# A change to a kernel

A Trainium2 kernel in raw Bass. Each change is traced through the code before it is run; then its result is given, and at the end why.

## The inputs

From the reference program:

~~~python
D_MODEL = 2048
BATCH = 1
SEQ = 256
DEPTH = 2
EXPAND = 2
D_INNER = EXPAND * D_MODEL
PLE_DIM = 256
N_MIXERS = 2
POOL_WINDOWS = (2, 4, 8, 16)
N_POOL_GROUPS = len(POOL_WINDOWS)
POOL_GROUP_DIM = D_INNER // N_POOL_GROUPS
LRU_HEADS = 16
LRU_BLOCK = D_INNER // LRU_HEADS
CONV_WIDTH = 4
LRU_C = 8.0
RMS_EPS = 1e-6
N_POOL_LAYERS = (DEPTH + 1) // 2
N_LRU_LAYERS = DEPTH // 2
MLA_HEADS = 8
MLA_NOPE = 128
MLA_ROPE = 64
MLA_QK = MLA_NOPE + MLA_ROPE
MLA_V = 128
MLA_Q_RANK = 512
MLA_KV_RANK = 512
MLA_WIDTH = MLA_HEADS * MLA_V
ROPE_THETA = 10000.0
Q_BLOCK = 128
SGU_GROUPS = 8
SGU_CHUNK = 128
SGU_WIDTH = 1024
SGU_GROUP_DIM = SGU_WIDTH // SGU_GROUPS
GLA_HEADS = 4
GLA_DK = 128
GLA_DV = 256
GLA_GATE_RANK = 16
GLA_TAU = 16.0
GLA_CHUNK = 128
GLA_WIDTH = GLA_HEADS * GLA_DV
N_BRANCH = 3
BRANCH_WIDTH = 1024
EPS = 1e-6
IN_COLS = sum(IN_SIZES)
IN_SPLITS = tuple(int(c) for c in np.cumsum(IN_SIZES)[:-1])
_drawn_inputs = setup_inputs
def setup_inputs(seed=0):
    out = dict(first_inputs(seed))
    for name, value in second_inputs(seed + 1).items():
        if name != "x":
            out[name + "_2"] = value
    return out
def setup_inputs(seed=0):
    import zlib
    import numpy as np
    out = dict(_drawn_inputs(seed))
    spreads = {}
    factors = {'conv_b': 3.203,
     'lru_ba': 8.0,
     'lru_bx': 8.0,
     'g_ple_in': 3.72,
     'norm_g_2': 8.0,
     'mla_cq_norm_2': 8.0,
     'mla_ckv_norm_2': 8.0,
     'mla_w_uq_2': 3.654,
     'mla_q_norm_2': 8.0,
     'mla_k_norm_2': 8.0,
     'sgu_v_norm_2': 8.0,
     'sgu_b_s_2': 8.0,
     'gla_w_a2_2': 5.455,
     'gla_b_a_2': 8.0,
     'gla_o_norm_2': 8.0}
    for name, (base, spread) in spreads.items():
        noise = np.random.default_rng([zlib.crc32(name.encode()), seed]).standard_normal(out[name].shape)
        drawn = base * np.exp(spread * noise) if base else spread * noise
        out[name] = __import__('jax').numpy.asarray(drawn.astype(out[name].dtype))
    for name, factor in factors.items():
        out[name] = (out[name] * factor).astype(out[name].dtype)
    return out
~~~

## The kernel

This version passes the check below. Parts that the changes do not touch are left out, as marked.

~~~python
from contextlib import ExitStack
import numpy as np
import concourse.bass as bass
from concourse import mybir
P = 128
HALF = P // 2
T = 256
D = 2048
DI = 4096
ND = D // P
NI = DI // P
PLE = 256
NP_ = PLE // P
UNIT_TILES = 8
UNIT = UNIT_TILES * P
SLOTS = 4
LOOKAHEAD = SLOTS - 1
BANKS = 4
# ... lines 19 to 25 stand in the diff
ALL_BANKS = 7
WIDE_BANKS = (2, 3, 5, 6)
NEXT_BANKS = (0, 1, 4, 2, 3, 5, 6)
EPS = 1e-6
POOL_WINDOWS = (2, 4, 8, 16)
PAD = 16
TAPS = 4
HEADS = 16
A_HEADS, NOPE, ROPE, RANK = 8, 128, 64, 512
# ... lines 35 to 47 left out
        self.depth, self.operand = depth, operand
class Stage:
    def __init__(self, name, products, turns, readers):
        self.name, self.products, self.turns, self.readers = name, products, turns, readers
# ... lines 52 to 57 left out
        self.units = tile // UNIT_TILES
# ... lines 59 to 63 left out
        self.fed = name in FED
# ... lines 65 to 80 left out
    def link(self, eng, ins):
        ins.then_inc(self.sem, 1)
        self.steps += 1
        eng.wait_ge(self.sem, self.steps)
# ... lines 85 to 117 left out
def build(nc, weights, x_in, p_in, channels, inv_counts, tables, positions, w_a2, w_s, b_s, x_scratch,
          out):
    with ExitStack() as ctx:
        def sb(name, shape, dt=F32, into=ctx):
            return into.enter_context(nc.sbuf_tensor(name, shape, dt))
        def sem(name):
            return ctx.enter_context(nc.semaphore(name))
        raw = sb("raw", [P, SLOTS, UNIT])
        w_hi = sb("w_hi", [P, SLOTS, UNIT], F32R)
# ... lines 127 to 139 left out
        ones_col, eps_col, eps4_col, eps128_col = (power[:, 2:3], power[:, 3:4], power[:, 1:2],
# ... lines 141 to 153 left out
        def place(name, at, shape, dt=F32):
            with ExitStack() as over:
                if at:
                    sb(f"under_{name}", [P, int(at * 256)], F32, over)
                return sb(name, shape, dt, over)[:]
# ... lines 159 to 165 stand in the diff
        latent = place("latent", 32, [P, 8, 2 * T], F32R)
        pos_int = place("pos_int", 96, [P, T], mybir.dt.int32)
        gqk, g_v = place("gqk", 0, [P, 8, T]), place("g_v", 8, [P, 2, 1024])
        g_x, g_e = place("g_x", 16, [P, 4, T]), place("g_e", 20, [P, 4, T])
        g_d = [place("g_d0", 16, [P, 4, T]), place("g_d1", 20, [P, 4, T])]
        b_cum, g_q = place("b_cum", 24, [P, 4, T]), place("g_q", 28, [P, 4, T])
        wa2 = place("wa2", 56, [P, 512])
        g_o, g_a = place("g_o", 96, [P, 8, T]), place("g_a", 104, [P, 3, P])
        g_sq, g_rstd = place("g_sq", 105.5, [P, 2, T]), place("g_rstd", 107.5, [P, T])
        ka = place("ka", 112.5, [P, T])
# ... lines 176 to 194 left out
        ms_bank = ctx.enter_context(nc.psum_tensor("ms_bank", [P, 2 * T], F32))
        pm = ctx.enter_context(nc.psum_tensor("pm", [P, 3, 2 * T], F32))
        raw_in = [sem(f"raw_in{s}") for s in range(SLOTS)]
        hi_done, lo_done, pe_mark = sem("hi_done"), sem("lo_done"), sem("pe_mark")
        dve_read, act_read = sem("dve_read"), sem("act_read")
        act_ready, res_ready = sem("act_ready"), sem("res_ready")
        pool_done, tile_split = sem("pool_done"), sem("tile_split")
# ... lines 202 to 207 left out
        ms_ready, root_ready, rstd_ready = (sem("ms_ready"),
                                                      sem("root_ready"), sem("rstd_ready"))
        sq_used, sq_ahead, sq_last, sq_summed, scaled = sem("sq_used"), sem("sq_ahead"), sem("sq_last"), sem("sq_summed"), sem("scaled")
        lru_root, lru_p, lru_at, lru_m, lru_b, lru_y = (
            sem("lru_root"), sem("lru_p"), sem("lru_at"), sem("lru_m"), sem("lru_b"),
# ... lines 213 to 241 left out
        def stage(name, products, turns, signals, count=None, readers=None):
# ... lines 243 to 249 left out
        for layer in range(2):
# ... lines 251 to 255 left out
            else:
                stage("conv", [Product(ND, from_xs) for _ in range(4)], NI // 4, "t q p")
                lru = []
# ... lines 259 to 261 left out
                stage("lru", lru, HEADS // 4, "t q p", count=NI,
                      readers="AAAADD" * 4)
            stage("squared", [Product(NI, from_inner) for _ in range(4)], ND // 4, "p", readers="AAAA")
            stage("plain", [Product(NP_, lambda turn, k: xs[:, ND - NP_ + k, :]) for _ in range(16)], 1, "",
                  readers="AAAD" * 4)
            stage("gate", [Product(ND, from_xs) for _ in range(4)], ND // 4, "t q p")
            stages[-1].counts = {"t": ND, "q": ND, "p": ND - 2}
        for layer in (2, 3):
# ... lines 270 to 292 left out
        unit0 = bank0 = mark0 = 0
# ... lines 294 to 309 left out
        norms = {}
# ... lines 311 to 340 left out
        READ = {"D": dve_read, "A": act_read}
        def read_of(s, i, j):
            e = s.readers[j]
            return READ[e], i * s.readers.count(e) + (s.read0[e] + s.readers[:j + 1].count(e))
# ... lines 345 to 386 left out
        def _(sp):
            def load(n, slot):
                if n >= n_units:
                    return
                wait(sp, lo_done, n - SLOTS + 1)
                sp.dma_start(raw[:, slot, :], weights[n]).then_inc(raw_in[slot], 16)
# ... lines 393 to 397 left out
            def store(i, j0, j1):
                s = stages[-1]
                sp.wait_ge(*read_of(s, i, j1 - 1))
# ... lines 401 to 415 left out
        def _(pe):
            def products(s, i, ready, after, side):
                tile = 0
                for j, p in enumerate(s.products):
                    bank = product_bank(s, i, j)
                    held = occupant(s, i, j)
                    if held is not None:
                        pe.wait_ge(*read_of(*held))
                    k = 0
                    while k < p.depth:
                        u, c = divmod(p.first_tile + k, UNIT_TILES)
                        n = min(p.depth - k, UNIT_TILES - c)
                        slot = (s.unit0 + u) % SLOTS
                        unit = i * s.units + (s.unit0 + u + 1)
                        if c == 0:
                            pe.wait_ge(hi_done, unit)
                        for t in range(n):
                            if ready is not None:
                                ready(j, k + t)
                            w = slice((c + t) * P, (c + t + 1) * P)
# ... lines 436 to 441 stand in the diff
                            pe.wait_ge(lo_done, unit)
                        for t in range(n):
                            w = slice((c + t) * P, (c + t + 1) * P)
                            ins = nc.tensor.matmul(bank, w_lo[:, slot, w], p.operand(i, k + t)[:, 0:T],
                                                   start=False, stop=(k + t == p.depth - 1))
                        ins.then_inc(pe_mark, 1)
# ... lines 448 to 453 stand in the diff
                    if held is not None:
                        pe.wait_ge(*read_of(*held))
                depth, per_unit = s.units * UNIT_TILES // 4, UNIT_TILES // 4
                for u in range(s.units):
                    slot, unit = (s.unit0 + i * s.units + u) % SLOTS, i * s.units + (s.unit0 + u + 1)
                    pe.wait_ge(hi_done, unit)
                    for r in range(per_unit):
                        k, w = u * per_unit + r, slice(r * 2 * T, (r + 1) * 2 * T)
                        x = s.products[0].operand(i, k)
# ... lines 463 to 475 left out
            def mean_square(l, which, source):
                wait(pe, root_ready, norms[l, which])
# ... lines 478 to 481 left out
            def first_turn(s, operand, ready, after_unit):
                for j in range(4):
                    held = occupant(s, 0, j)
                    if held is not None:
                        pe.wait_ge(*read_of(*held))
                width = 8 if s.fed else 4
                for u in range(s.units * width // 4):
                    slot = (s.unit0 + u) % SLOTS
                    tile_of = [divmod(u * UNIT_TILES + c, width) for c in range(UNIT_TILES)]
                    pe.wait_ge(hi_done, s.unit0 + u + 1)
                    for c, (k, j) in enumerate(tile_of):
# ... lines 493 to 497 left out
                        nc.tensor.matmul(bank, w_hi[:, slot, w], operand[:, k, T:2 * T], start=False, stop=False,
                                         skip_group_check=True)
                    pe.wait_ge(lo_done, s.unit0 + u + 1)
# ... lines 501 to 515 left out
            def token_column(source):
                for tb in range(2):
                    ins = nc.tensor.matmul(ms_bank[:, T + tb:T + tb + 1], source[:, tb * P:(tb + 1) * P],
                                           tab[:, TABLE["ident"]][:, 0:1], start=(tb == 0), stop=(tb == 1),
                                           skip_group_check=True)
                ins.then_inc(tok_ready, 1)
            def latent_norms(c):
                yield 16
                pe.wait_ge(tok_read, 2 * c + 1)
                pe.wait_ge(pool_done, ends[c + 2, "latent"]["p"])
# ... lines 526 to 565 left out
            def gla(c):
# ... lines 567 to 571 left out
                pe.wait_ge(rstd_ready, norms[c + 2, "enter"] + 1)
# ... lines 573 to 580 left out
            def gla_results(c):
                for h in range(G_HEADS):
# ... lines 583 to 589 left out
                    if h == 0:
                        yield 23
                        pe.wait_ge(rstd_ready, norms[c + 2, "ckv"] + 1)
                        pe.wait_ge(root_ready, norms[c + 2, "gla0"] + 1)
# ... lines 594 to 610 left out
            def attention_sums(c, r):
                pe.wait_ge(att_qsq, 4 * c + r + 1)
                half = r % 2
                for tb in range(2):
# ... lines 615 to 620 left out
                    for h in range(4):
                        ins = nc.tensor.matmul(pm[:, 2, at + h:at + h + 1], q_sq[:, h, tok],
                                               ones_col, start=False,
                                               stop=(r == 3 and tb == 1 and h == 3),
                                               skip_group_check=True)
# ... lines 626 to 754 left out
        def _(sc):
# ... lines 756 to 784 left out
                def split(u):
                    n_ = s.unit0 + u + LOOKAHEAD
                    split_hi(n_, n_ % SLOTS, used_before(s, u // s.units, u % s.units))
# ... lines 788 to 904 left out
            def attention(c):
# ... lines 906 to 922 left out
                for r in range(2):
                    yield 75 + 2 * r
                    sc.wait_ge(att_spread, 2 * c + r + 1)
                    for b in range(2):
                        at = 4 * r + 2 * b
                        nc.scalar.activation(k_rstd[:, at:at + 2, :].rearrange("p a b -> p (a b)"),
                                             pm[:, b, :], ACT.Copy, scale=float(D)).then_inc(att_krstd, 1)
# ... lines 930 to 953 left out
            for n, s in enumerate(stages):
# ... lines 955 to 1000 left out
                def turn(i):
                    for u in range(s.units):
# ... lines 1003 to 1018 left out
                        for i_, j in events(s, i, u):
# ... lines 1020 to 1030 left out
                            if s.name == "squared":
                                sc.wait_ge(pe_mark, product_end(s, i_, j))
                                wait(sc, pool_done, m + (s.base["p"] - 3))
# ... lines 1034 to 1040 left out
                            if s.name == "latent":
                                sc.wait_ge(*read_of(s, i_, j))
# ... lines 1043 to 1047 left out
                            if s.name == "mix" and j % 2 == 0:
                                slot = (j // 2) % 2
                                sc.wait_ge(*read_of(s, i_, j))
# ... lines 1051 to 1056 left out
                            if s.name in ("silu", "za", "zc", "zb"):
                                sc.wait_ge(*read_of(s, i_, j))
                                wait(sc, pool_done, m + (s.base["p"] - 3))
# ... lines 1060 to 1090 left out
                def tanh_z(i, h, j):
                    z = i * 8 + 2 * h + j
                    sc.wait_ge(*read_of(named[1, "lru"], i, 6 * h + 4 + j))
                    wait(sc, pool_done, z + (named[1, "lru"].base["p"] - 1))
                    nc.scalar.activation(act[:, j, :], act[:, 2 + j, :], ACT.Tanh, scale=0.5)\
                        .then_inc(act_ready, 1)
                def gate_tanh(m):
                    sc.wait_ge(*read_of(s, m // 4, m % 4))
                    nc.scalar.activation(act[:, m % 4, :], val[:, m % 4, :], ACT.Tanh,
                                         scale=0.5).then_inc(act_ready, 1)
                def last_tap(m):
                    sc.wait_ge(*read_of(s, m // 4, m % 4))
# ... lines 1103 to 1126 left out
        def _(ve):
            link = lambda ins: dve_chain.link(ve, ins)
            def split_lo(n, slot):
                if n >= n_units:
                    return
                ve.wait_ge(hi_done, n + 1)
                nc.vector.tensor_tensor(w_lo[:, slot, :], raw[:, slot, :], w_hi[:, slot, :].bitcast(F32),
                                        ALU.subtract).then_inc(lo_done, 1)
            def product(s, i, j):
                ve.wait_ge(pe_mark, product_end(s, i, j))
                return product_bank(s, i, j)
            def norm(l, which, dest):
                q = norms[l, which]
                ve.wait_ge(root_ready, q + 1)
                nc.vector.reciprocal(dest[:, 0:T], rms[:]).then_inc(rstd_ready, 1)
                ve.wait_ge(rstd_ready, q + 1)
            def update(f, chunk):
                k0, k1 = CHUNKS[chunk]
                o_ = o_buf[:, k0:k1, :]
                if f in (2, 4):
                    ve.wait_ge(scaled, (f // 2 - 1) * ND + k1)
                link(nc.vector.tensor_tensor(o_, o_, rstd_r[:, None, :].broadcast_to([P, k1 - k0, T]), ALU.mult))
                nc.vector.tensor_tensor(x_buf[:, k0:k1, :], x_buf[:, k0:k1, :], o_, ALU.add)\
                    .then_inc(x_updated, 1)
            def lows(f, gain, chunk):
                for k in range(*CHUNKS[chunk]):
                    ve.wait_ge(x_hi, f * ND + k + 1)
                    nc.vector.scalar_tensor_tensor(
                        out=xs[:, k, T:2 * T], in0=x_buf[:, k, :], scalar=col(gain, k),
                        in1=xs[:, k, 0:T].bitcast(F32), op0=ALU.mult, op1=ALU.subtract)\
                        .then_inc(xs_ready, 1)
            def fed_turn(s, f, gain):
                def split(u):
                    n_ = s.unit0 + u + LOOKAHEAD
                    split_lo(n_, n_ % SLOTS)
# ... lines 1162 to 1176 left out
                elif f == 5:
                    lows(f, gain, 5)
                    for u in range(7):
                        split(u)
                else:
                    if s.name != "gate":
                        update(f, 0)
                        lows(f, gain, 0)
                        update(f, 1)
# ... lines 1186 to 1196 stand in the diff
                    lows(f, gain, 4)
                    update(f, 5)
                    split(5)
                    split(6)
                    lows(f, gain, 5)
                for u in range(7, 2 * s.units):
# ... lines 1203 to 1208 stand in the diff
                ve.wait_ge(pos_ready, 16)
                ve.wait_ge(tables_in, 16)
                ang, n_ = sq[:], acc_kv[:]
                link(nc.vector.tensor_copy(n_, pos_int[:]))
                link(nc.vector.tensor_scalar(ang, n_, tab[:, TABLE["inv_freq"]], None, ALU.mult))
                magic = 1.5 * 2.0 ** 23
                link(nc.vector.tensor_scalar(n_, ang, 1.0 / (2 * np.pi), magic, ALU.mult, ALU.add))
                link(nc.vector.tensor_scalar(n_, n_, magic, None, ALU.subtract))
# ... lines 1217 to 1230 left out
            def gla_difference(c, n, levels):
                h, half = divmod(n, 2)
                b_ = b_cum[:, h, :]
# ... lines 1234 to 1241 left out
            def gla_select(c, n):
# ... lines 1243 to 1247 left out
                for t in range(3 if half else 4):
                    level = 4 * half + t
# ... lines 1250 to 1264 left out
            def gla(c):
                yield -15
                ve.wait_ge(tok_ready, 2 * c + 1)
                nc.vector.tensor_copy(tok_rstd[:, 0:2], ms_bank[:, T:T + 2]).then_inc(tok_read, 1)
# ... lines 1269 to 1274 left out
                x_, e_ = flat(g_x), flat(g_e)
# ... lines 1276 to 1303 left out
            def gla_results(c):
                for h in range(G_HEADS):
# ... lines 1306 to 1312 left out
                    if h == 0:
                        yield 24
                        ve.wait_ge(tok_ready, 2 * c + 2)
                        nc.vector.tensor_copy(tok_rstd[:, 2:4], ms_bank[:, T:T + 2]).then_inc(tok_read, 1)
            def spatial_gate(c):
# ... lines 1318 to 1320 left out
                nc.vector.tensor_scalar(s_col, s_col, 1.0 / 1024, 4 * EPS, ALU.mult, ALU.add).then_inc(sgu_var, 1)
# ... lines 1322 to 1325 left out
                for g in range(S_GROUPS):
# ... lines 1327 to 1329 left out
                    nc.vector.scalar_tensor_tensor(
# ... lines 1331 to 1333 left out
                        op0=ALU.mult, op1=ALU.add).then_inc(sgu_read, 1)
# ... lines 1335 to 1341 left out
            def softmax_start(c, h):
                g, s_, slot = c * A_HEADS + h, att_s[h % 2], h % 2
# ... lines 1344 to 1361 left out
            def softmax_end(c, h):
                g, p_, slot = c * A_HEADS + h, probs[h % 2], h % 2
# ... lines 1364 to 1368 left out
            def attention(c):
# ... lines 1370 to 1376 left out
                nc.vector.tensor_tensor(q_sq[:, 4:6, :], r1[:], r2[:], ALU.add).then_inc(att_rsq, 1)
# ... lines 1378 to 1418 left out
            nc.vector.memset(mean_d[:], 1.0 / D).then_inc(mean_made, 1)
# ... lines 1420 to 1426 left out
            nc.vector.memset(win[:], 0.0).then_inc(consts_ready, 1)
            ve.wait_ge(gain_in, 16)
            def lru_decay():
# ... lines 1430 to 1445 left out
                link(nc.vector.scalar_tensor_tensor(out=t_, in0=t_, scalar=1.0, in1=s_,
                                                    op0=ALU.add, op1=ALU.mult))
                link(nc.vector.tensor_scalar(s_, col("lru_L", 0, NI), -LRU_C / 2, 0.0, ALU.mult, ALU.max))
                link(nc.vector.scalar_tensor_tensor(out=decay[:], in0=t_, scalar=LRU_C, in1=s_,
                                                    op0=ALU.mult, op1=ALU.add))
                yield
# ... lines 1452 to 1457 stand in the diff
            feeds = gelus = 0
            side = None
            half_done = []
            decay_steps = lru_decay()
            for n, s in enumerate(stages):
                l = s.layer
                if n and s.name not in ("pooled", "lru", "squared", "uq", "uk", "uv"):
                    wait(ve, pool_done, s.base["p"])
                if s.fed:
                    if s.name != "gate" and 0 < feeds < 5:
                        norm(feeds // 2 - 1, "gate", rstd_r)
                    fed_turn(s, feeds, f"g_pre{l}" if l < 2 and s.name != "gate" else f"g_ple_in{l}" if l < 2 else
# ... lines 1470 to 1472 left out
                    side = Side(latent_norms(l - 2), gla_results(l - 2), gla(l - 2), spatial_gate(l - 2),
                                attention(l - 2))
                def first(i, j):
                    m = i * s.width + j
# ... lines 1477 to 1484 stand in the diff
                                                ALU.mult).then_inc(dve_read, 1)
                    elif s.name == "pooled":
                        nc.vector.tensor_scalar(wide[:, m, :], product(s, i, j), col("pool_b", m),
                                                col("pool_scale", m), ALU.add, ALU.mult)\
                            .then_inc(dve_read, 1)
                    elif s.name in ("silu", "gate", "za", "zc", "zb", "ub", "latent"):
                        if s.name in ("latent", "ub"):
                            wait(ve, pool_done if s.name == "latent" else inner_ready,
                                 (s.base["p"] if s.name == "latent" else gelus) + m - 3)
                        nc.vector.tensor_tensor(v, product(s, i, j), rstd_x[:], ALU.mult)\
                            .then_inc(dve_read, 1)
                    elif s.by_token:
# ... lines 1497 to 1505 left out
                        nc.vector.tensor_scalar(dest, product(s, i, j), tok_rstd[:, at + j:at + j + 1], None,
                                                ALU.mult).then_inc(dve_read, 1)
                    elif s.name in ("rope_k", "gqk", "uq", "uk"):
# ... lines 1509 to 1512 left out
                        nc.vector.tensor_tensor(dest, source, r_[:], ALU.mult).then_inc(dve_read, 1)
                    elif s.name == "mix":
                        pair, q = i * (s.width // 2) + j // 2, j // 2
                        v, a = val[:, 2 * (q % 2) + j % 2, :], act[:, q % 2, :]
                        if j % 2 == 0:
                            nc.vector.tensor_tensor(v, product(s, i, j), rstd_x[:], ALU.mult)\
                                .then_inc(dve_read, 1)
# ... lines 1520 to 1523 left out
                        if branch == 0:
                            wait(ve, pool_done, m + (s.base["p"] - 1))
                        nc.vector.scalar_tensor_tensor(
                            out=v if branch else sum_, in0=a, scalar=1.0, in1=product(s, i, j),
                            op0=ALU.add, op1=ALU.mult).then_inc(dve_read, 1)
                        if branch:
                            ve.wait_ge(*read_of(s, i, j))
# ... lines 1531 to 1533 left out
                    elif s.name == "wo":
                        nc.vector.scalar_tensor_tensor(
                            out=x_buf[:, m, :], in0=product(s, i, j), scalar=0.5, in1=x_buf[:, m, :],
                            op0=ALU.mult, op1=ALU.add).then_inc(dve_read, 1)
                    elif s.name == "conv":
                        x_ = taps_in[:, j % 2, :]
                        nc.vector.tensor_tensor(x_[:, PAD:], product(s, i, j), rstd_x[:], ALU.mult)\
                            .then_inc(dve_read, 1)
                def second(i, j):
# ... lines 1543 to 1546 left out
                    elif s.name == "conv":
                        x_, o_ = taps_in[:, j % 2, :], wide[:, m, :]
# ... lines 1549 to 1580 left out
                def gate_last():
                    for m, dest, made in ((ND - 2, val[:, 1, :], sq_ahead), (ND - 1, val[:, 0, :], sq_last)):
# ... lines 1583 to 1586 left out
                        nc.vector.tensor_tensor(dest, gated[:, m, :], gated[:, m, :], ALU.mult).then_inc(made, 1)
# ... lines 1588 to 1605 left out
                def gates(i, h):
                    t, m = i * 4 + h, i * 8 + 2 * h
                    ve.wait_ge(*read_of(s, i, 6 * h + 1))
                    for j in range(2):
                        d = decay[:, m + j:m + j + 1]
                        ins = nc.vector.tensor_scalar(val[:, j, :], lru_act[h % 2][:, j, :], 1.0, d,
                                                      ALU.add, ALU.mult)
                    ins.then_inc(lru_p, 1)
# ... lines 1614 to 1620 left out
                def scan(i, h):
                    t, m = i * 4 + h, i * 8 + 2 * h
                    ve.wait_ge(lru_b, t + 1)
# ... lines 1624 to 1629 left out
                def read_z(i, h, j):
                    v = act[:, 2 + j, :]
                    nc.vector.tensor_tensor(v, product(s, i, 6 * h + 4 + j), rstd_x[:], ALU.mult)\
                        .then_inc(dve_read, 1)
                def finish_z(i, h, j):
                    z = i * 8 + 2 * h + j
                    ve.wait_ge(act_ready, z + (named[1, "lru"].base["t"] + 1))
                    a, v = act[:, j, :], act[:, 2 + j, :]
                    link(nc.vector.scalar_tensor_tensor(out=a, in0=a, scalar=1.0, in1=v,
                                                        op0=ALU.add, op1=ALU.mult))
                    nc.vector.tensor_tensor(a, a, wide[:, z, :], ALU.mult).then_inc(res_ready, 1)
                def lru_unit(i, u):
                    h, q = divmod(u, 5)
                    last = None if i == h == 0 else (i, h - 1) if h else (i - 1, 3)
                    if q == 0:
# ... lines 1645 to 1654 stand in the diff
                        read_z(i, h, 0)
                    elif q == 4:
                        read_z(i, h, 1)
                def turn(i):
                    for u in range(s.units):
                        n_ = s.unit0 + u + LOOKAHEAD
                        if s.name == "plain" and u == 2:
                            update(feeds, 2)
                        if s.name == "plain" and u == 3:
                            lows(feeds, f"g_ple_in{l}", 2)
# ... lines 1665 to 1671 stand in the diff
                        if s.name == "lru":
                            lru_unit(i, u)
                            continue
                        new = events(s, i, u)
# ... lines 1676 to 1697 left out
                        if s.name == "squared" and i == 1 and u == 3:
                            ve.wait_ge(p_hi, l + 1)
                            for k in range(NP_):
                                x_ = xs[:, ND - NP_ + k, :]
                                nc.vector.tensor_tensor(x_[:, T:2 * T], p_raw[:, k, :], x_[:, 0:T].bitcast(F32),
                                                        ALU.subtract).then_inc(p_ready, 1)
# ... lines 1704 to 1736 left out
        def _(gp):
            link = lambda ins: pool_chain.link(gp, ins)
            def split(dest, source):
                link(nc.gpsimd.tensor_copy(dest[:, 0:T], source))
                nc.gpsimd.tensor_tensor(dest[:, T:2 * T], source, dest[:, 0:T].bitcast(F32),
                                        ALU.subtract).then_inc(pool_done, 1)
            def gla(c):
                for n in range(2 * G_HEADS):
                    yield scored_at(n) - 3
                    gp.wait_ge(gla_decay, c * 2 * G_HEADS + n + 1)
                    h, half = divmod(n, 2)
                    for t in range(4):
# ... lines 1749 to 1751 left out
                        if t == 0:
                            gp.wait_ge(gla_q, c * 2 * G_HEADS + n + 1)
                        ins = nc.gpsimd.tensor_tensor(decay_, decay_, key, ALU.mult)
                    ins.then_inc(gla_k, 1)
            def spatial_gate(c):
                yield 51
                gp.wait_ge(sgu_var, c + 1)
                nc.gpsimd.tensor_tensor(s_rstd, s_col, power[:, 0:1].broadcast_to([P, 2]), ALU.pow)\
                    .then_inc(sgu_rstd, 1)
            def attention(c):
                yield 66
                gp.wait_ge(gla_out, (c + 1) * G_HEADS)
                nc.gpsimd.memset(q_rope, 0.0).then_inc(q_cleared, 1)
            def sum_squares(f):
                wait(gp, xs_ready, (f + 1) * ND if f in LATE_SUMS else 0)
                wait(gp, x_updated, f * len(CHUNKS))
                for b in range(1, 4):
                    gp.wait_ge(x_sq, f * 4 + b + 1)
                    ins = nc.gpsimd.tensor_tensor(sq_sum, sq_sum, (act if b % 2 else val)[:, :, :], ALU.add)
                    if b < 3:
                        ins.then_inc(sq_used, 1)
                        gp.wait_ge(sq_used, f * 2 + b)
# ... lines 1774 to 1776 left out
            gp.wait_ge(consts_ready, 1)
            side = None
            feeds = 0
            for n, s in enumerate(stages):
# ... lines 1781 to 1787 left out
                if s.name == "latent":
                    if l == 2:
                        gp.wait_ge(rope_done, 2)
                    link(nc.gpsimd.memset(acc_kv[:], 0.0))
                if s.name in ("squared", "gate", "latent"):
                    before_ = {"squared": "out", "gate": "gate", "latent": "cq"}
                    wait(gp, ms_ready, norms[l, before_[s.name]])
                    link(nc.gpsimd.memset(acc[:], 0.0))
                def post(i, j, group=None):
                    m = i * (4 if s.name == "mix" else s.width) + j
                    if s.name == "gate" and m >= ND - 2:
                        return
                    wait(gp, pool_done, m + s.base["p"])
                    if s.name == "window":
                        x_ = win[:, j % 4, :]
                        gp.wait_ge(*read_of(s, i, j))
                        wait(gp, tile_split, m - 3)
                        src = x_
# ... lines 1806 to 1818 stand in the diff
                        split(inner[:, m, :] if s.name == "silu" else y_abc[:, m + first_tile, :],
                              act[:, j % 4, :])
                    elif s.name == "mix":
                        gp.wait_ge(res_ready, m + (s.base["q"] + 1))
                        split(merged[:, m, :], act[:, 2 + j % 2, :])
                    elif s.name == "latent":
                        gp.wait_ge(*read_of(s, i, j))
                        a, sum_ = val[:, j % 4, :], (acc if m < 4 else acc_kv)[:]
                        link(nc.gpsimd.tensor_tensor(sq[:], a, a, ALU.mult))
                        nc.gpsimd.tensor_tensor(sum_, sum_, sq[:], ALU.add).then_inc(pool_done, 1)
                        gp.wait_ge(pool_done, m + (s.base["p"] + 1))
                    elif s.name == "conv":
                        gp.wait_ge(res_ready, m + (s.base["q"] + 1))
                        split(inner[:, m, :], wide[:, m, :])
                    elif s.name == "squared":
                        gp.wait_ge(*read_of(s, i, j))
                        nc.gpsimd.tensor_tensor(acc[:], acc[:], val[:, j, :], ALU.add).then_inc(pool_done, 1)
                        gp.wait_ge(pool_done, m + (s.base["p"] + 1))
                    elif s.name == "gate":
                        gp.wait_ge(res_ready, m + (s.base["q"] + 1))
                        a = gated[:, m, :]
                        link(nc.gpsimd.tensor_tensor(sq[:], a, a, ALU.mult))
                        nc.gpsimd.tensor_tensor(acc[:], acc[:], sq[:], ALU.add).then_inc(pool_done, 1)
# ... lines 1842 to 1858 stand in the diff
                                gp.wait_ge(res_ready, z + (s.base["q"] + 1))
                                split(inner[:, z, :], act[:, j, :])
                    elif s.name in ("vb", "ub"):
                        for j in range(s.width):
                            side.run(at_end(s, i, j) - (0 if s.name == "vb" and i and j else 1))
                            gelu_inner(i * s.width + j)
                    else:
                        for j in range(4 if s.name == "mix" else s.width):
                            if s.name == "mix":
                                side.run(at_end(s, i, 6 * j + 5) - 1)
                            elif s.name == "latent":
                                side.run(at_end(s, i, j) - 1)
                            elif side is not None:
# ... lines 1872 to 1877 stand in the diff
                        v, a = (b[:, 2 * (m % 2):2 * (m % 2) + 2, :] for b in (val, act))
                    gp.wait_ge(*read_of(s, *divmod(m, s.width)))
                    wait(gp, res_ready, m + (s.base["q"] - (1 if s.by_token else 3)))
                    link(nc.gpsimd.tensor_tensor(a, v, v, ALU.mult))
                    link(nc.gpsimd.tensor_scalar(a, a, GELU_C, 1.0, ALU.mult, ALU.add))
                    nc.gpsimd.tensor_tensor(a, a, v, ALU.mult).then_inc(inner_ready, 1)
                if s.name == "window":
                    gp.wait_ge(counts_in, 16)
                    for group in range(4):
# ... lines 1887 to 1899 left out
                if s.name == "wo" and l == 2:
                    gp.wait_ge(x_sq, 5 * 4 + 2)
                    nc.gpsimd.tensor_tensor(sq_sum, val[:, :, :], act[:, :, :], ALU.add).then_inc(sq_used, 2)
                    for b, block_ in ((2, val), (3, act)):
                        gp.wait_ge(x_sq, 5 * 4 + b + 1)
                        gp.wait_ge(sq_used, 5 * 2 + b)
# ... lines 1906 to 1921 left out
    for level in range(LEVELS - 1):
# ... lines 1923 to 1935 left out
        np.concatenate([np.broadcast_to(t[k], (P, n)) for k, n in TABLES], 1).astype(np.float32))
def kernel(**inputs):
# ... lines 1938 to 1961 left out
    for l in range(2):
# ... lines 1963 to 1976 left out
        gates = tiles(w[:, part["gate"]]).reshape(3, ND, ND, P, P)
# ... lines 1978 to 1993 left out
    for l in range(2):
# ... lines 1995 to 1998 left out
        for k, g in (("q", a["mla_q_norm_2"][l]), ("k", a["mla_k_norm_2"][l])):
            named[f"g{k}_nope{l}"] = g[:NOPE]
            named[f"g{k}_r1{l}"] = np.tile(g[NOPE:NOPE + ROPE // 2], 4)
            named[f"g{k}_r2{l}"] = np.tile(g[NOPE + ROPE // 2:], 4)
# ... lines 2003 to 2009 stand in the diff
        "p_in": np.ascontiguousarray(np.stack([feature_major(a["p"][l, 0]) for l in range(2)])),
        "channels": channels,
        "tables": constant_tables(),
        "positions": np.ascontiguousarray(np.broadcast_to(a["positions_2"][0], (P, T))),
        "w_a2": w_a2,
# ... lines 2015 to 2021 stand in the diff
             "b_s")
    aps = [nc.dram_tensor(k, arrays[k].shape, mybir.dt.from_np(arrays[k].dtype),
                          kind="ExternalInput").ap() for k in order]
# ... lines 2025 to 2029 left out
    return np.ascontiguousarray(got.transpose(2, 1, 0)).reshape(1, T, D)
~~~

## The check

Each version is built for the chip and then run in the instruction-level simulator with its race detector on. The run must end, and the outputs must be finite and agree with the reference within bounds. A version can fail by a data race, a semaphore race, a deadlock, NaN or inf, wrong values, a read of memory that it has not written, or a refusal by the build. The simulator fills memory that was never written with NaN and refuses most reads of bytes that still belong to an earlier tile. The race detector takes semaphore waits and drains, with what follows from them, as order. Queue order serves between TensorE's matmuls and transposes, except in the row-tile case below; on another engine it does not order a compute instruction's write after an earlier compute instruction's read, whatever the distance. It also counts as data races, when nothing orders them, two engines on one PSUM bank and 32-partition quadrant, reads included; two matmuls from different row tiles of one tiling mode into one bank and quadrant; and two Pool instructions in which different Q7 cores both read or both write the same 16 partitions, the cores being counted from each operand's start partition. A wait on an engine's compute instruction covers its earlier compute instructions. Most reads of SBUF or PSUM bytes last written under another tensor's name are refused, padding included.

## Change 1, to the kernel above

~~~diff
--- before.py
+++ after.py
@@ -19,7 +19,9 @@
 FED = ("window", "gate", "conv", "gqk")
 BY_TOKEN = ("gv", "uv", "vb")
 CHUNKS = ((0, 1), (1, 2), (2, 4), (4, 8), (8, 12), (12, 16))
-LATE_SUMS = (2, 4)
+SETTLED = ((0, "window", 2), (0, "pooled", 1), (0, "silu", 0), (0, "squared", 1), (0, "gate", 2), (1, "conv", 2),
+           (1, "squared", 1), (1, "gate", 2))
+LATE_SUMS = (1, 2, 3, 4)
 FIRST_X = ((0, 2), (2, 4), (4, 8), (8, 12), (12, 16))
 MIX_ORDER = (2, 1, 0)
 LRU_BANKS = 6
@@ -159,7 +161,7 @@
         inner, wide = place("inner", 0, [P, NI, 2 * T], F32R), place("wide", 64, [P, NI, T])
         o_buf, x_buf = wide[:, 0:ND, :], wide[:, ND:NI, :]
         gated = place("gated", 0, [P, ND, T])
-        win, inv_count = place("win", 96, [P, 6, PAD + T]), place("inv_count", 103, [P, 4, T])
+        win, inv_count = place("win", 96, [P, 6, PAD + T]), place("inv_count", 103, [P, 4, PAD])
         lru_act = [place("lru_act0", 96, [P, 4, T]), place("lru_act1", 100, [P, 4, T])]
         y_abc, merged = place("y_abc", 0, [P, 24, 2 * T], F32R), place("merged", 48, [P, ND, 2 * T], F32R)
         sq_sum = place("sq_sum", 40, [P, 4, T])
@@ -436,6 +438,8 @@
                             x = p.operand(i, k + t)
                             nc.tensor.matmul(bank, w_hi[:, slot, w], x[:, 0:T], start=(k + t == 0), stop=False)
                             nc.tensor.matmul(bank, w_hi[:, slot, w], x[:, T:2 * T], start=False, stop=False)
+                        if j == k == 0 and (s.layer, s.name, i) in SETTLED:
+                            settle(s, i, n - 1)
                         if c == 0:
                             if side is not None:
                                 side.run(at_unit(s, i, u) - 1)
@@ -448,6 +452,11 @@
                         k += n
                     if after is not None and j == after[0]:
                         after[1]()
+            def settle(s, i, tile):
+                slot, x = (s.unit0 + i * s.units) % SLOTS, s.products[0].operand(i, 0)
+                for _ in range(2):
+                    nc.tensor.matmul(ms_bank[:, T:T + P], w_hi[:, slot, tile * P:(tile + 1) * P], x[:, 0:P],
+                                     start=True, stop=True, skip_group_check=True)
             def token_products(s, i, side):
                 for j in range(2):
                     held = occupant(s, i, j)
@@ -1186,11 +1195,20 @@
                         lows(f, gain, 1)
                         update(f, 2)
                         lows(f, gain, 2)
-                    split(0)
-                    update(f, 3)
-                    split(1)
-                    split(2)
-                    lows(f, gain, 3)
+                    if s.name == "gate":
+                        update(f, 3)
+                        split(0)
+                        lows(f, gain, 3)
+                        split(1)
+                        for j in (11, 15):
+                            read_plain(j)
+                        split(2)
+                    else:
+                        split(0)
+                        update(f, 3)
+                        split(1)
+                        split(2)
+                        lows(f, gain, 3)
                     update(f, 4)
                     split(3)
                     split(4)
@@ -1203,6 +1221,9 @@
                     split(u)
                     if u == (15 if f in LATE_SUMS else 14):
                         norm(s.layer, "ple" if s.name == "gate" else "enter", rstd_x)
+            def read_plain(j):
+                plain = named[s.layer, "plain"]
+                nc.vector.tensor_copy(gated[:, j, :], product(plain, 0, j)).then_inc(dve_read, 1)
             def flat(a):
                 return a.rearrange("p a b -> p (a b)")
             def rope_angles():
@@ -1452,6 +1473,8 @@
             def window_split(m):
                 a = act[:, m % 4, :]
                 ve.wait_ge(pool_done, m + (stages[0].base["p"] + 1))
+                link(nc.vector.scalar_tensor_tensor(out=a, in0=a, scalar=1.0 / POOL_WINDOWS[m // 8],
+                                                    in1=win[:, m % 4, PAD:], op0=ALU.mult, op1=ALU.subtract))
                 link(nc.vector.tensor_copy(inner[:, m, 0:T], a))
                 nc.vector.tensor_tensor(inner[:, m, T:2 * T], a, inner[:, m, 0:T].bitcast(F32),
                                         ALU.subtract).then_inc(tile_split, 1)
@@ -1477,8 +1500,9 @@
                     if s.name == "conv" and m >= 2:
                         ve.wait_ge(res_ready, m + (s.base["q"] - 1))
                     v = val[:, j % 4, :]
-                    if s.name == "plain" and s.readers[j] == "D":
-                        nc.vector.tensor_copy(gated[:, m, :], product(s, i, j)).then_inc(dve_read, 1)
+                    if s.name == "plain":
+                        if s.readers[j] == "D" and j < 11:
+                            read_plain(j)
                     elif s.name == "window":
                         wait(ve, pool_done, m + (s.base["p"] - 3))
                         nc.vector.tensor_tensor(win[:, j % 4, PAD:], product(s, i, j), rstd_x[:],
@@ -1645,10 +1669,11 @@
                         if last:
                             scan(*last)
                     elif q == 1:
+                        gates(i, h)
+                        ahead = i * s.units + s.unit0 + u + 1 + LOOKAHEAD
+                        split_lo(ahead, ahead % SLOTS)
                         if last:
                             finish_z(*last, 0)
-                        gates(i, h)
-                        if last:
                             finish_z(*last, 1)
                     elif q == 2:
                         one_minus_a2(i, h)
@@ -1665,7 +1690,7 @@
                         gate_end = s.name == "gate" and i == 3 and u == s.units - 1
                         if gate_end:
                             gate_last()
-                        if i >= 2 or not s.fed:
+                        if (i >= 2 or not s.fed) and not (s.name == "lru" and u % 5 == 2):
                             split_lo(i * s.units + n_, (i * s.units + n_) % SLOTS)
                         if gate_end:
                             continue
@@ -1806,13 +1831,11 @@
                         for level in range(group + 1):
                             dst = win[:, 4 + level % 2, :]
                             back = PAD - (1 << level)
-                            link(nc.gpsimd.tensor_tensor(dst[:, PAD:], src[:, PAD:],
-                                                         src[:, back:back + T], ALU.add))
+                            link(nc.gpsimd.tensor_tensor(act[:, j % 4, :] if level == group else dst[:, PAD:],
+                                                         src[:, PAD:], src[:, back:back + T], ALU.add))
                             src = dst
-                        link(nc.gpsimd.tensor_tensor(src[:, PAD:], src[:, PAD:],
-                                                     inv_count[:, group, :], ALU.mult))
-                        nc.gpsimd.tensor_tensor(act[:, j % 4, :], src[:, PAD:], x_[:, PAD:],
-                                                ALU.subtract).then_inc(pool_done, 1)
+                        start = act[:, j % 4, 0:PAD]
+                        nc.gpsimd.tensor_tensor(start, start, inv_count[:, group, :], ALU.mult).then_inc(pool_done, 1)
                     elif s.name in ("silu", "za", "zc", "zb"):
                         gp.wait_ge(res_ready, m + (s.base["q"] + 1))
                         first_tile = {"za": 0, "zb": 8, "zc": 16}.get(s.name)
@@ -1842,17 +1865,15 @@
                         gp.wait_ge(pool_done, m + (s.base["p"] + 1))
                 def turn(i):
                     if s.name == "lru":
+                        if i == 0:
+                            gated_input(0)
                         for h in range(4):
                             t, m = i * 4 + h, i * 8 + 2 * h
-                            u_ = wide[:, m:m + 2, :]
-                            gate_ = lru_act[h % 2][:, 2:4, :]
-                            gp.wait_ge(*read_of(s, i, 6 * h + 3))
-                            link(nc.gpsimd.tensor_tensor(gate_, gate_, ones_col[:, None, :].broadcast_to([P, 2, T]),
-                                                         ALU.add))
-                            link(nc.gpsimd.tensor_tensor(gate_, gate_, u_, ALU.mult))
                             b_ = lru_act[h % 2][:, 0:2, :]
                             gp.wait_ge(lru_root, t + 1)
-                            nc.gpsimd.tensor_tensor(b_, b_, gate_, ALU.mult).then_inc(lru_b, 1)
+                            nc.gpsimd.tensor_tensor(b_, b_, lru_act[h % 2][:, 2:4, :], ALU.mult).then_inc(lru_b, 1)
+                            if t + 1 < HEADS:
+                                gated_input(t + 1)
                             for j in range(2):
                                 z = m + j
                                 wait(gp, pool_done, z + s.base["p"])
@@ -1872,6 +1893,13 @@
                                 later = (i, j + 1) if j + 1 < s.width else (i + 1, 0)
                                 side.run((at_end(s, *later) if later[0] < s.turns else at_end(s, i, j) + 1) - 1)
                             post(i, j)
+                def gated_input(t):
+                    i, h = divmod(t, 4)
+                    gate_ = lru_act[h % 2][:, 2:4, :]
+                    gp.wait_ge(*read_of(s, i, 6 * h + 3))
+                    link(nc.gpsimd.tensor_tensor(gate_, gate_, ones_col[:, None, :].broadcast_to([P, 2, T]),
+                                                 ALU.add))
+                    link(nc.gpsimd.tensor_tensor(gate_, gate_, wide[:, 2 * t:2 * t + 2, :], ALU.mult))
                 def gelu_inner(m):
                     v, a = val[:, m % 4, :], act[:, m % 4, :]
                     if s.by_token:
@@ -2003,7 +2031,7 @@
     w_a2 = np.zeros((2, P, 512), np.float32)
     w_a2[:, ROPE:ROPE + 16] = a["gla_w_a2_2"]
     channels = np.ascontiguousarray(np.concatenate([columns(named[k]) for k, _ in CHANNELS], 1))
-    counts = np.stack([1.0 / np.minimum(np.arange(1, T + 1), w) for w in POOL_WINDOWS])
+    counts = np.stack([w / np.minimum(np.arange(1, PAD + 1), w) for w in POOL_WINDOWS])
     arrays = {
         "weights": weights,
         "x_in": np.ascontiguousarray(feature_major(a["x"][0])),
@@ -2015,7 +2043,7 @@
         "w_s": np.ascontiguousarray(a["sgu_w_s_2"].transpose(0, 3, 1, 2)),
         "b_s": np.ascontiguousarray(np.broadcast_to(a["sgu_b_s_2"][:, None], (2, P, S_GROUPS, P))),
         "inv_counts": np.ascontiguousarray(
-            np.broadcast_to(counts.astype(np.float32)[None], (P, 4, T))),
+            np.broadcast_to(counts.astype(np.float32)[None], (P, 4, PAD))),
     }
     nc = bacc.Bacc("TRN2", target_bir_lowering=False, num_devices=1, dynamic_dma_scratch_size=1024)
     order = ("weights", "x_in", "p_in", "channels", "inv_counts", "tables", "positions", "w_a2", "w_s",
~~~

### Trace

1. The diff in order.
   - `SETTLED` is new. `LATE_SUMS` grows to (1, 2, 3, 4), which moves a Pool wait and the unit of `norm`.
   - `inv_count` and its DRAM input shrink to 16 columns.
   - `settle` adds two matmuls into `ms_bank[:, T:T+P]`.
   - In the gate's `fed_turn`, `update` and `split` are reordered and plain tiles 11 and 15 are read there through `read_plain`.
   - Window pooling: Pool sums into `act`, and DVE scales and subtracts.
   - LRU on DVE: `gates` and one `split_lo` move ahead of `finish_z`.
   - LRU on Pool: the gate product moves one head ahead through `gated_input`.
   - `counts` becomes w / min(t, w).

2. `settle` operands. It runs when `j == k == 0`, after `pe.wait_ge(hi_done, unit)` and after every `ready(j, k + t)`. With `k == 0` on the first product, `n - 1` lies inside the unit just used. Its slot adds `i * s.units`, while the product loop's slot omits it. Window, silu, gate and conv have 64 tiles, so 8 units; squared has 128, so 16. Both are multiples of 4 and the slots agree. The weight slot is not released early, because `ins.then_inc(pe_mark, 1)` comes later on the same engine. The moving operand is 128 columns of the F32R high half.

3. `settle` in PSUM. `ms_bank` is 512 fp32, one bank, also read by ScalarE for the root. Can a root read meet the new write? For ("window", 2), DVE waits `root_ready` in `norm`, then reads early products with `rstd_x` and increments `dve_read`. PE passes `pe.wait_ge(*read_of(*held))` for turn 2 before `settle`. That chain orders the root first. Gate 2 and conv 2 follow the same chain after their norms. Pooled 1, silu 0 and both squared 1 come later with no new norm in between. DVE reads columns T and T+1 only in layers 2 and 3.

4. `settle` and accumulation. `start=True` clears the bits of the whole bank, as the Trainium skill's PSUM page states. An open mean-square group would be damaged. The sums for "out" and "gate" finish after squared and gate, and their products are still running at these turns. `first_turn` checks four held banks for eight tiles, and WIDE_BANKS has four entries, which fits two halves per bank without `ms_bank`. `product_bank` itself is left out.

5. `LATE_SUMS`. For f = 1, Pool now waits `xs_ready` ≥ 32. DVE issues all sixteen `lows` before the loop `for u in range(7, 2 * s.units)`, none of them after the norm. Norm moves from u = 14 to u = 15, and the range ends at 15, so it still runs once. f = 3 is the same with 64.

6. Gate's reads of 11 and 15. `read_plain` takes `s` from the DVE loop; under the gate it has the same layer, so `named[s.layer, "plain"]` is right. The DVE reads stay in the order 3, 7, 11, 15, and they precede the gate's own, so `dve_read` counts hold. With seven banks, plain 14 reuses tile 7's bank and 15 reuses tile 8's; tile 7 is still read in the plain turn.

7. Can the delay deadlock? `split(0)` concerns gate unit 3, whose slot was plain's last unit; that needs plain's PE work only. `split(1)` concerns gate unit 4, in the slot of gate unit 0, so PE must have passed the four held waits of `first_turn`. Were tile 11 or 15 the occupant of one of those banks, DVE would wait at `split(1)` before its own read. `occupant` and `product_bank` are left out, so this stays possible and unproved. Three banks, 0, 1 and 4, lie outside WIDE_BANKS and could hold these tiles.

8. Window arithmetic. Group 0 writes `act` from the source at offset 1. Group 3 runs levels 0 to 3, the last into `act`. The first 16 columns are multiplied by w / min(t, w), then DVE multiplies by 1/w and subtracts the input: sum / min(t, w) − x, as before. Tile m // 8 gives groups 0 to 3 for m = 0..31.

9. Window ordering. Pool's write of `act[:, j % 4]` follows `wait(gp, tile_split, m - 3)`, which covers tile m − 4's split. The in-place start product follows a linked add. DVE reads `win` after `pool_done`. Its new read must precede `first(m + 4)`, which overwrites the slot; the read is linked, so completion is waited if `window_split(m)` is issued first. The call sites are not printed. `inv_count` is written and read at the same 16-column shape, and `win` ends at 102.375 KiB, below 103.

10. LRU splits. At q = 1 the loop top splits u, then `lru_unit` splits u + 1, and u % 5 == 2 skips it. No number is lost, and the order of `lo_done` holds. This split needs PE to finish unit q = 1 and ScalarE to reach its split. `tanh_z` waits `z + base - 1`, so tile z − 2, finished one head earlier. `gates` is now before the split, so `lru_p` does not block. `one_minus_a2` already followed that split.

11. Does the moved `gates` lose an order? It writes `val[:, 0:2]`. Formerly `finish_z(*last, 0)`, with its `link`, stood between `scan(*last)` and it. The skill's VectorE page gives no queue order as a fence for visibility, and the check refuses queue order for a write after a read. If `scan` reads `val[:, 0:2]` and ends without a wait, this would be a race. Those lines are left out, and `lru_y` may close it. `finish_z` itself still has its link before reading `wide`.

12. Pool in the LRU. `gated_input(0)` waits ScalarE's read of product 3. For t + 1 it writes the other half of the `lru_act` pair, both steps linked. `wide` for t + 1 is changed by scan t + 1 only after `lru_b`, which follows. Delaying the splits of head t until ScalarE reads head t + 1 makes no cycle: that read precedes anything needing those splits, as `tanh_z` reaches back two tiles. The guard `t + 1 < HEADS` stops at 15.

13. Weighing. No printed line proves a fault. The riskiest new access is `settle` on `ms_bank`, closed by the held wait behind `root_ready`. Two open doubts rest on unseen lines: a deadlock over tiles 11 and 15 at `split(1)`, and a race of `gates` after `scan`. A pass is the likelier forecast.

Verdict before the run: it passes the check (chance of passing: 64 in 100).

### Result

The version failed with a data race.

~~~text
PsumBankConflict: PSUM bank conflict (core 0): PE WRITE(ms_bank) and the earlier Activation READ(ms_bank) both use PSUM bank 4, partitions 0-31, and nothing orders them: the earlier instruction is Activation instruction #45 and engine PE is only synchronized with Activation instructions through #43.
Prior Instruction I-33076 : ACT Activation wait:S[ms_ready]>=1 out=[dt.float32@rms_set:[[256, 128], [1, 256]]] in=[dt.float32@ms_bank_set:[[512, 128], [1, 256]], dt.float32@power_set+3:[[6, 128], [1, 1]], 1, 0] func=ActivationFunctionType.Sqrt  update:S[root_ready]++1
Current Instruction I-2823 :  PE Matmult out=[dt.float32@ms_bank_set+256:[[512, 128], [1, 128]]] in=[dt.float32r@xs_set:[[8192, 128], [1, 128]], dt.float32r@w_hi_set+896:[[4096, 128], [1, 128]]] start_tensor_calc=True stop_tensor_calc=True tile_size=(128, 128) tile_position=(0, 0) 
~~~

## Trying a fix

The message says that Activation #45, a Sqrt waiting `ms_ready` >= 1, reads `ms_bank` columns 0-255, and PE, ordered only through #43, writes columns 256-383 of bank 4. That writer is the new `settle`: moving operand `xs`, weights at 896, hence tile 7, in the ("window", 2) turn. Step 3 took the held wait as its order behind `root_ready`. Likely turn 2 starts in a bank outside WIDE_BANKS: unused in the first stage, so `held` is None, and later occupied by an older stage whose read precedes the new norm. Gate 2 and conv 2 likely have the same gap. The repair has to make PE wait for the stage's own root before writing. `settle` serves all three; pooled, silu and squared turns follow on PE, with no new norm between.

~~~diff
--- before.py
+++ after.py
@@ -454,4 +454,6 @@
                         after[1]()
             def settle(s, i, tile):
+                if s.fed:
+                    pe.wait_ge(root_ready, norms[s.layer, "ple" if s.name == "gate" else "enter"] + 1)
                 slot, x = (s.unit0 + i * s.units) % SLOTS, s.products[0].operand(i, 0)
                 for _ in range(2):
~~~

The wait names the norm that DVE takes in the same fed turn, so the Sqrt has read the bank before either matmul writes it. The next root needs a later PE sum, so its increment follows this wait. A deadlock would need the mean square to be issued after `settle`; for window the run shows it earlier, for gate and conv that is likely. Tiles 11 and 15 and the moved `gates` may still hide faults. Chance of passing: 66 in 100.

The patched version passed the check.

The run confirms that waiting on `root_ready` cures the fault and that `settle` with the wait does not deadlock at the four fed turns of `SETTLED`: window, conv and the gate of both layers. It ran all four waits at once, so a need for them in gate and conv is unproven; the empty bank is a guess at left-out lines. "A deadlock would need" is too narrow: a Sqrt queued behind later PE work would also do it. PE now waits for the root at these turns; the patched version was not run on a chip.

## Why change 1 failed

The check and the Trainium skill's PSUM page both order engines by bank and quadrant, so disjoint columns do not help. Before the change, `mean_square` guarded the bank by its own `wait(pe, root_ready, norms[l, which])`; `settle` had no such line. A chip can be harmed: that page measured TensorE writes against ScalarE reads, disjoint columns included, giving `PSUM_COLLISION` and mostly wrong reads when they overlap.

The trace in hindsight. Step 3 failed: "PE passes `pe.wait_ge(*read_of(*held))` for turn 2 before `settle`." It assumed that product 0 had an occupant, and one read after the norm. The guard `if held is not None` and the two bank tuples argue against that. Step 7 even names "Three banks, 0, 1 and 4, lie outside WIDE_BANKS" without carrying it back to step 3. Counting `hi_done` would have shown that, at LOOKAHEAD 3, it reaches only the split of u = 13, before the unit of DVE's norm, so that it could not be trusted to cover the root.

"Gate 2 and conv 2 follow the same chain" is unproved in the same way. No run tried those two without the wait. Step 13 repeats the error by calling the access closed.

The doubts of step 7 (tiles 11 and 15) and step 11 (`gates` after `scan`) rest on code that the patched version keeps; neither stopped it in the simulator.

To carry over. When a matmul is added into a PSUM bank and quadrant that another engine reads, name the wait, or the chain of waits, that orders the matmul against that very read; a wait on a bank's previous occupant counts only if the occupant exists for that product and was read after the event in question.
